# A change to a kernel

A Trainium2 kernel in Tile. Each change is traced through the code before it is run; then its result is given, and at the end why.

## The inputs

From the reference program:

~~~python
D_MODEL = 2048
BATCH = 1
SEQ = 256
DEPTH = 2
N_A_LAYERS = DEPTH // 2
N_B_LAYERS = DEPTH - N_A_LAYERS
N_META = 16
D_FF = 4 * D_MODEL
GDN_HEAD_DIM = 128
GDN_QK_HEADS = D_MODEL // 128
GDN_V_HEADS = 2 * GDN_QK_HEADS
GDN_QK_DIM = GDN_QK_HEADS * GDN_HEAD_DIM
GDN_V_DIM = GDN_V_HEADS * GDN_HEAD_DIM
GDN_CONV_DIM = 2 * GDN_QK_DIM + GDN_V_DIM
GDN_IN_DIM = GDN_CONV_DIM + GDN_V_DIM + 2 * GDN_V_HEADS
GDN_CONV_K = 4
CHUNK = 64
DIFF_HEADS = D_MODEL // 256
DIFF_QK_DIM = 128
DIFF_V_DIM = 2 * DIFF_QK_DIM
DIFF_Q_DIM = DIFF_HEADS * 2 * DIFF_QK_DIM
DIFF_KV_DIM = DIFF_Q_DIM + DIFF_HEADS * DIFF_V_DIM
ROT_DIM = DIFF_QK_DIM // 4
ROPE_THETA = 500000.0
Q_BLOCK = 128
EPS = 1e-6
kernel_name = 'yoco_gdn_diffattn_hybrid'
_drawn_inputs = setup_inputs
def setup_inputs(seed: int = 0) -> dict:
    key = jax.random.key(seed)
    ks = jax.random.split(key, 17)
    f32 = jnp.float32
    def dense(k, shape, fan_in):
        return jax.random.normal(k, shape, f32) * fan_in ** -0.5
    def gain(k, shape):
        return 1.0 + 0.05 * jax.random.normal(k, shape, f32)
    x = jax.random.normal(ks[0], (BATCH, SEQ, D_MODEL), f32)
    meta_tokens = jax.random.normal(ks[1], (N_META, D_MODEL), f32)
    norm_gains = gain(ks[2], (DEPTH, 4, D_MODEL))
    mlp_w_up = dense(ks[3], (DEPTH, D_MODEL, D_FF), D_MODEL)
    mlp_w_down = dense(ks[4], (DEPTH, D_FF, D_MODEL), D_FF)
    gdn_w_in = dense(ks[5], (N_A_LAYERS, D_MODEL, GDN_IN_DIM), D_MODEL)
    gdn_conv_w = dense(ks[6], (N_A_LAYERS, GDN_CONV_K, GDN_CONV_DIM), GDN_CONV_K)
    gdn_a_log = jnp.log(jax.random.uniform(ks[7], (N_A_LAYERS, GDN_V_HEADS), f32, 1.0, 16.0))
    dt = jnp.exp(jax.random.uniform(ks[8], (N_A_LAYERS, GDN_V_HEADS), f32,
                                    math.log(1e-3), math.log(1e-1)))
    gdn_dt_bias = dt + jnp.log(-jnp.expm1(-dt))
    gdn_o_norm = gain(ks[9], (N_A_LAYERS, GDN_HEAD_DIM))
    gdn_w_out = dense(ks[10], (N_A_LAYERS, GDN_V_DIM, D_MODEL), GDN_V_DIM)
    kv_norm = gain(ks[11], (D_MODEL,))
    w_kv = dense(ks[12], (D_MODEL, DIFF_KV_DIM), D_MODEL)
    diff_w_q = dense(ks[13], (N_B_LAYERS, D_MODEL, DIFF_Q_DIM), D_MODEL)
    diff_lambda = 0.1 * jax.random.normal(ks[14], (N_B_LAYERS, 4, DIFF_QK_DIM), f32)
    diff_subln = gain(ks[15], (N_B_LAYERS, DIFF_V_DIM))
    diff_w_o = dense(ks[16], (N_B_LAYERS, DIFF_HEADS * DIFF_V_DIM, D_MODEL), DIFF_HEADS * DIFF_V_DIM)
    return {'x': x, 'meta_tokens': meta_tokens, 'norm_gains': norm_gains,
            'mlp_w_up': mlp_w_up, 'mlp_w_down': mlp_w_down,
            'gdn_w_in': gdn_w_in, 'gdn_conv_w': gdn_conv_w, 'gdn_a_log': gdn_a_log,
            'gdn_dt_bias': gdn_dt_bias, 'gdn_o_norm': gdn_o_norm, 'gdn_w_out': gdn_w_out,
            'kv_norm': kv_norm, 'w_kv': w_kv, 'diff_w_q': diff_w_q, 'diff_lambda': diff_lambda,
            'diff_subln': diff_subln, 'diff_w_o': diff_w_o}
def setup_inputs(seed=0):
    import zlib
    import numpy as np
    out = dict(_drawn_inputs(seed))
    spreads = {}
    factors = {'diff_lambda': 14.21}
    for name, (base, spread) in spreads.items():
        noise = np.random.default_rng([zlib.crc32(name.encode()), seed]).standard_normal(out[name].shape)
        drawn = base * np.exp(spread * noise) if base else spread * noise
        out[name] = __import__('jax').numpy.asarray(drawn.astype(out[name].dtype))
    for name, factor in factors.items():
        out[name] = (out[name] * factor).astype(out[name].dtype)
    return out
~~~

## The kernel

This version passes the check below. Parts that the changes do not touch are left out, as marked.

~~~python
import heapq
import math
from contextlib import ExitStack
import concourse.bass as bass
import concourse.tile as tile
from concourse import mybir
from concourse._compat import with_exitstack
from concourse.masks import make_identity
F32 = mybir.dt.float32
F32R = mybir.dt.float32r
I32 = mybir.dt.int32
AF = mybir.ActivationFunctionType
ALU = mybir.AluOpType
AX = mybir.AxisListType
P = 128
D = 2048
KT = D // P
HD = D // 2
NM = 16
SEQ = 256
L = SEQ + NM
EPS = 1e-6
CH = [(0, 128), (128, 128), (256, 16)]
NB = 8
# ... lines 25 to 29 left out
TQ = HB * NM
# ... lines 31 to 57 left out
class Flow:
    def __init__(self):
        self.now, self.n, self.heap = 0.0, 0, []
    def add(self, gen, wait=0.0):
        self.n += 1
        heapq.heappush(self.heap, (self.now + wait, self.n, gen))
        self.tick(0.0)
    def step(self):
        due, _, gen = heapq.heappop(self.heap)
# ... lines 67 to 71 left out
    def tick(self, dt):
        end = self.now + dt
        while self.heap and self.heap[0][0] <= end:
            self.step()
        self.now = end
    def until(self, done):
        while not done():
            self.step()
@with_exitstack
def trunk(ctx: ExitStack, tc: tile.TileContext, a):
    nc = tc.nc
    const = ctx.enter_context(tc.tile_pool(name="const", bufs=1))
    wpool = ctx.enter_context(tc.tile_pool(name="wpool", bufs=3))
    accp = ctx.enter_context(tc.tile_pool(name="accp", bufs=1))
    xpool = ctx.enter_context(tc.tile_pool(name="xpool", bufs=1))
    npool = ctx.enter_context(tc.tile_pool(name="npool", bufs=2))
# ... lines 88 to 101 left out
    ring = {"held": [], "row": [], "i": 0, "pools": [wpool] * 3, "spare": []}
    flow = Flow()
    halves_of, kept = {}, []
    def halves_tile(pool, tag):
        ring[tag] = ring.get(tag, -1) + 1
# ... lines 107 to 118 left out
    def load_w(src, how=None, raw=None):
        raw = load_raw(src, raw)
        his, los = [], []
        with tc.high_priority() if how is None else ExitStack():
            for q in range(2):
                part = raw[:, q * HD:(q + 1) * HD]
# ... lines 125 to 132 left out
                upper = nc.scalar.activation(hi, part, AF.Copy)
                way = "v" if how is None else how[q]
                if way == "held":
                    if ring["square"].ins.engine == upper.ins.engine:
                        in_order(upper, ring["square"])
                    ring["held"].append((lo, part, hi))
                else:
                    eng = nc.gpsimd if way == "g" else nc.vector
                    inst = eng.tensor_tensor(lo, part, hi.bitcast(F32), ALU.subtract)
# ... lines 142 to 146 left out
    def mm3(ps, hi, lo, w0, xh, xl, nk, k0, N, part=slice(None), after=None, pair=True):
        both = halves_of[id(xh)] if pair and 2 * N <= 512 else None
        for k in range(nk)[part]:
# ... lines 150 to 152 left out
            if both is not None:
# ... lines 154 to 156 left out
                one = nc.tensor.matmul(ps[:, :2 * N].rearrange("p (t n) -> p t n", t=2), wh, both[:, :, k0 + k, :N],
# ... lines 158 to 160 left out
                ring["mm"] = one
            else:
                one = nc.tensor.matmul(ps[:, :N], wh, rh, start=(k == 0), stop=False)
                nc.tensor.matmul(ps[:, :N], wl, rh, start=False, stop=False)
                ring["mm"] = nc.tensor.matmul(ps[:, :N], wh, rl, start=False, stop=(k == nk - 1))
            if k == 0 and after is not None:
                in_order(one, after)
            flow.tick(3 * N / 2400.0)
    def whole(out, ps, N, pair=True):
# ... lines 170 to 172 left out
        return nc.scalar.copy(out, ps[:, :N])
    def in_order(inst, last):
        tc.add_manual_dep(inst.ins, last.ins.name, NOSYNC, reason="order")
    def warm(bank, n, after):
        for _ in range(n):
            inst = nc.tensor.matmul(bank[:, 512 - P:], ident, ident, start=True, stop=True)
# ... lines 179 to 188 left out
    def add_ss(ss, src, m, N, eng, bank=None):
        if m == 0:
            ss.append(npool.tile([P, L], F32, tag="ss", name="ss", bufs=1))
            return [nc.scalar.activation(ss[0][:, :N], src, AF.Square)]
# ... lines 193 to 196 left out
        if m < KT - NSQ or eng is nc.gpsimd or bank is not None:
            one = nc.scalar.activation(sq[:, :N], src, AF.Square)
        else:
            one = nc.vector.tensor_tensor(sq[:, :N], src, src, ALU.mult)
            eng = nc.vector
        if m == KT - 1:
            ss.append(sq)
            return [one]
        return [one, eng.tensor_tensor(ss[0][:, :N], ss[0][:, :N], sq[:, :N], ALU.add)]
    def squares(m, N, ss, acc, gi, after=None, bank=None):
# ... lines 207 to 209 left out
        if m < PRE[gi // 2]:
            nc.scalar.activation(acc[:, m, :N], acc[:, m, :N], AF.Copy, scale=gains[:, gi, m:m + 1])
        if after is not None and m > 0:
            tc.add_manual_dep(inst, after.ins.name, NOSYNC, reason="order")
    ALL, LATE = CH, CH[:2]
    def token_means(ss, at, pool, e=None, after=None, idle=None):
        n = len(at)
        pst = pool.tile([P, 512], F32, tag="s", name="pst")
        last = nc.tensor.matmul(pst[:, :n], ident, (eps if e is None else e)[:, :n], start=True, stop=False)
        if after is not None or "mm" in ring:
            in_order(last, ring["mm"] if after is None else after)
        for i, part in enumerate(ss):
# ... lines 222 to 228 stand in the diff
        ring["pst"] = last
        return pst[:, :n]
    def token_rstd(x):
        return rsqrt(x, "rsn", [P, x.shape[1]])
    def new_rows(pool):
        return pool.tile([P, 512], F32, tag="s", name="psr")
    def to_rows(y, at, psr, after=None):
# ... lines 236 to 242 stand in the diff
        return psr
    def rows_copy(psr):
        r = ring["p"].tile([P, L], F32, tag="rstd", name="rstd", bufs=1)
        nc.scalar.copy(r, psr[:, :L])
        return r
    def split_scaled(hi, lo, src, g):
        nc.scalar.activation(hi, src, AF.Copy, scale=g)
        nc.vector.scalar_tensor_tensor(lo, src, g, hi.bitcast(F32), ALU.mult, ALU.subtract)
    def load_const(name, shape):
# ... lines 252 to 259 left out
    xt = x0.tile([P, KT, L], F32, name="xt")
# ... lines 261 to 263 left out
    ident = const.tile([P, P], F32, name="ident")
    make_identity(nc, ident)
    inv = const.tile([P, 1], F32, name="inv")
    nc.gpsimd.memset(inv, 1.0 / D)
# ... lines 268 to 273 left out
    one = tri[:, P - 1:P]
# ... lines 275 to 278 left out
    nc.sync.dma_start(abias, a["abias"].broadcast_to([P, 2, 32]))
    xh, xl = halves_tile(xpool, "x2")
    r0 = npool.tile([P, L], F32, tag="ss", name="r0", bufs=1)
    unscaled = {}
    with tc.tile_pool(name="ps0", bufs=2, space=bass.MemoryType.PSUM) as ps0:
# ... lines 284 to 286 left out
        sq4 = [v0.tile([P, 4, L], F32, tag="sq4", name="sq4", bufs=4) for _ in quarters]
        with tc.high_priority():
            for i, q in enumerate(quarters):
                nc.scalar.activation(sq4[i], xt[:, q, :], AF.Square)
# ... lines 291 to 296 left out
        def plain(m, ks):
            for k in ks:
# ... lines 299 to 306 left out
        with tc.high_priority():
            psr = to_rows(y, ALL, new_rows(ps0))
            nc.scalar.copy(r0, psr[:, :L])
            for q in quarters:
                nc.vector.tensor_tensor(xt[:, q, :], xg[:, q, :], psr[:, None, :L].broadcast_to([P, 4, L]), ALU.mult)
                nc.scalar.copy(xh[:, q, :], xt[:, q, :])
# ... lines 313 to 316 left out
    with tc.tile_pool(name="lam", bufs=1) as lp:
        lamb = lp.tile([P, 4, P], F32, name="lamb")
        nc.sync.dma_start(lamb, a["lamb"].broadcast_to([P, 4, P]))
# ... lines 320 to 337 left out
    pss = ctx.enter_context(tc.tile_pool(name="pss", bufs=8 - PSM, space=bass.MemoryType.PSUM))
# ... lines 339 to 349 left out
    def add_normed(ss, N, gi, nxt, e=None, out=None):
        with tc.high_priority():
            at = ALL if N == L else LATE
            r1 = new_rows(pss)
            y = token_rstd(token_means(ss, at, pss, e, ring["mm"], r1))
            to_rows(y, at, r1, ring["pst"])
        groups, sums = GROUPS if out is None else GROUPS_OUT, {}
        if out is not None:
            for m in ONPE_OUT:
                sums[m] = psm.tile([P, 512], F32, tag="m", name="ps_sum")[:, :N]
                in_order(nc.tensor.matmul(sums[m], ident, hT[:, m, L - N:], start=True, stop=False), ring["psr"])
# ... lines 361 to 370 left out
        def gained(m):
            put("a", nc.scalar.activation(acc[:, m, :N], acc[:, m, :N], AF.Copy, scale=gains[:, gi, m:m + 1]))
        def scaled(m):
# ... lines 374 to 380 left out
            put("v", nc.vector.tensor_tensor(ts["tile"][:, m % 4:m % 4 + n, :N], acc[:, m:m + n, :N],
                                             r1[:, None, :N].broadcast_to([P, n, N]), ALU.mult))
        def added(m):
            key, eng = ("v", nc.vector) if m in (ONDVE if out is None else ONDVE_OUT) else ("g", nc.gpsimd)
            h = hT[:, m, t0:]
            if m in sums:
                nc.tensor.matmul(sums[m], ident, ts[m][:, :N], start=False, stop=True)
                put("a", nc.scalar.copy(h, sums[m]))
            else:
                put(key, eng.tensor_tensor(h, h, ts[m][:, :N], ALU.add))
            if nxt is not None:
# ... lines 392 to 394 left out
                else:
                    xs[m] = pss.tile([P, 512], F32, tag="s", name="x_ps")[:, :L - s0]
                    put("a", nc.scalar.activation(xs[m], hT[:, m, s0:], AF.Copy, scale=gains[:, g, m:m + 1]))
                    put("a", nc.scalar.copy(hi[:, m, :L - s0], xs[m]))
# ... lines 399 to 413 left out
        for m in range(KT + 2):
# ... lines 415 to 422 left out
            if m == HELD and ring["held"]:
                lo, part, hi = ring["held"].pop(0)
                put("v", nc.vector.tensor_tensor(lo, part, hi.bitcast(F32), ALU.subtract))
# ... lines 426 to 438 left out
        return halves_tile(xpool, "x2")
    def mlp(layer, N, xh, xl, ahead):
        at = ALL if N == L else LATE
        e = npool.tile([P, len(at)], F32, tag="eps_q2", name="eps_q2")
        NP_ = 8
        def eps_q2(ss):
            q2 = token_means(ss, at, pss)
            nc.scalar.activation(e, q2, AF.Square, scale=EPS ** 0.5)
            yield
        flow.add(stream_squares(N, eps_q2))
        yh, yl = new_y()
        def up(p):
            for i in range(8):
# ... lines 452 to 457 left out
                mm3(ps, hi, lo, 0, xh, xl, KT, 0, N, after=warm(ps, WARM[2], ring["psr"]) if p + i == 0 else None,
# ... lines 459 to 461 left out
                if pair and 2 * N <= 512:
                    nc.scalar.copy(v[:, :N], ps[:, N:2 * N])
                    nc.vector.tensor_tensor(v[:, :N], v[:, :N], ps[:, :N], ALU.add)
                    nc.vector.scalar_tensor_tensor(v[:, :N], v[:, :N], 0.0, v[:, :N], ALU.max, ALU.mult)
                    nc.scalar.copy(yh[:, q, :N], v[:, :N])
                else:
                    nc.scalar.activation(v[:, :N], ps[:, :N], AF.Relu)
                    nc.scalar.activation(yh[:, q, :N], v[:, :N], AF.Square)
# ... lines 470 to 496 left out
    wide_raw = xpool.tile([P, 2 * KT * L + EDGE], F32, tag="x2", name="wide_raw")
# ... lines 498 to 504 left out
    add_normed(ssm, L, 3, (qh, ql, 4, NM), e)
# ... lines 506 to 508 left out
    add_normed(ssm, SEQ, 5, (xh, xl, 6, NM))
# ... lines 510 to 512 left out
def gdn(ctx, tc, a, e):
# ... lines 514 to 516 left out
    psk = ctx.enter_context(tc.tile_pool(name="psk", bufs=PSK, space=bass.MemoryType.PSUM))
    ident, one, tri, gdnc, onorm, abias = (e[k] for k in ("ident", "one", "tri", "gdnc", "onorm", "abias"))
    load_w, mm3, rsqrt, xh, xl, new_acc, ssm = (e[k] for k in ("load_w", "mm3", "rsqrt", "xh", "xl", "new_acc", "ssm"))
    squares, flow, r0 = e["squares"], e["flow"], e["r0"]
    gc = ctx.enter_context(tc.tile_pool(name="gc", bufs=1))
# ... lines 522 to 526 left out
        ps = psm.tile([P, 512], F32, tag="m", name="ps_in")
        mm3(ps, hi, lo, 0, xh, xl, KT, 0, L)
        return ps
    gt = ctx.enter_context(tc.tile_pool(name="gt", bufs=2))
    LATE = CH[:2]
    gk = ctx.enter_context(tc.tile_pool(name="gk", bufs=4))
    def work(name):
        return gt.tile([P, HB, P], F32, tag="g1", name=name, bufs=G1)
    def gate_tile(name):
        return work(name).rearrange("p h i -> p (h i)")[:, :L]
    nat = gc.tile([P, 3, 64], F32, name="ba_nat")
    nc.vector.memset(nat[:, 2, :], 0.0)
    gnat, ngG, eG, neG, eGL, eLast = (
        gc.tile([P, 2, 3, 32] if i == 0 else [P, 3, 32], F32, name=name)
        for i, name in enumerate(("gnat", "ngG", "eG", "neG", "eGL", "eLast")))
# ... lines 542 to 555 stand in the diff
        nc.scalar.activation(nea, alog, AF.Exp)
        nc.vector.tensor_tensor(gn, gn, dtb, ALU.add)
        nc.vector.scalar_tensor_tensor(u, gn, -1.0, gn, ALU.mult, ALU.max)
        nc.scalar.activation(u, u, AF.Exp, scale=-1.0)
        nc.vector.tensor_scalar(bt, bt, -1.0, 87.0, ALU.mult, ALU.min)
        nc.scalar.activation(bt, bt, AF.Exp)
        nc.vector.tensor_scalar(s, u, 2.0, None, ALU.add)
        nc.vector.reciprocal(s, s)
        nc.vector.tensor_tensor(s, s, u, ALU.mult)
        nc.vector.tensor_tensor(s2, s, s, ALU.mult)
# ... lines 566 to 574 left out
        nc.sync.dma_start(b_dram, bt[:NM, 2, :])
# ... lines 576 to 579 left out
        for c, (o, n) in enumerate(CH):
            nc.tensor.matmul(pgv[:, 0, c, :], tri, gn[:, c, :], start=True, stop=True)
            nc.tensor.matmul(pgv[:, 1, c, :], one.broadcast_to([P, P]), gn[:, c, :], start=True, stop=True)
            nc.tensor.matmul(pr[:32, o:o + n], gn[:n, c, :], tri[:n, :n], start=True, stop=True)
        nc.scalar.copy(gnat, pgv)
        rows = gate_tile("g_rows")[:32]
        nc.scalar.copy(rows, pr[:32, :L])
        nc.sync.dma_start(g_dram, rows)
        by_head = lambda t: t.rearrange("i (b h) -> h i b", h=HB)
        for h in range(HB):
            nc.sync.dma_start(beta3[NM * h:NM * h + NM], by_head(b_dram)[h])
            for t in range(2):
                q = TQ * t + NM * h
                nc.sync.dma_start(G3[q:q + NM], g_dram[:, 256:L].rearrange("(b h) i -> h i b", h=HB)[h])
# ... lines 594 to 600 left out
        nc.scalar.activation(eG3, G3, AF.Exp)
        nc.vector.tensor_scalar(neG3, eG3, -1.0, None, ALU.mult)
        nc.vector.tensor_scalar(G3, G3, -1.0, None, ALU.mult)
        gated.append(True)
    G3, eG3, neG3 = (gc.tile([P, NB], F32, name=name) for name in ("G3", "eG3", "neG3"))
    beta3 = gc.tile([TQ, NB], F32, name="beta3")
    b_dram = dram.tile([NM, 32], F32, name="b_dram", bufs=1)
    g_dram = dram.tile([32, L], F32, name="g_dram", bufs=1)
    flow.add(decays(proj(96)))
    gain_h = gc.tile([P, 1], F32, name="gain_h")
# ... lines 611 to 618 stand in the diff
        ac = gt.tile([P, L], F32, tag="g272", name="cv_a", bufs=GB)
        x = ps
        if m in unscaled:
            x = gt.tile([P, L], F32, tag="g272", name="cv_x", bufs=GB)
            nc.vector.tensor_tensor(x, ps[:, :L], r0, ALU.mult)
        nc.scalar.activation(ac, x[:, :L], AF.Copy, scale=gdnc[:, m, 3:4])
        for j in (2, 1, 0):
            sh = 3 - j
            nc.vector.scalar_tensor_tensor(ac[:, sh:], x[:, :L - sh], gdnc[:, m, j:j + 1], ac[:, sh:],
                                           ALU.mult, ALU.add)
        th = ps[:, :L]
        nc.scalar.activation(th, ac, AF.Tanh, scale=0.5)
        nc.vector.scalar_tensor_tensor(out, th, 1.0, ac, ALU.add, ALU.mult)
    def forward(na, xt):
        parts, w, n = xt.shape
        tmp = gt.tile([parts, w, n], F32, tag="fw_t", name="fw_t", bufs=1)
        for i in range(1, n):
            b = na[:, None, 0:i + 1, i].broadcast_to([parts, w, i + 1])
            nc.vector.tensor_tensor(tmp[:, :, 0:i + 1], xt[:, :, 0:i + 1], b, ALU.mult)
            nc.vector.tensor_reduce(xt[:, :, i], tmp[:, :, 0:i + 1], AX.X, ALU.add)
# ... lines 639 to 645 stand in the diff
        kn = g["kn"] = gk.tile([P, 2, 2, P], F32, tag="kn", name="kn", bufs=2)
        def stats(h, t):
            yield SLACKST
            pk = psk.tile([P, 512], F32, tag="k", name="ps_kn")
            for c, (o, n) in enumerate(LATE):
                nc.tensor.transpose(pk[:n, c * P:(c + 1) * P], kq[:, h, t, o:o + n], ident)
            if t == 0:
                nc.scalar.copy(kn[:, :, h, :], pk[:, :256].rearrange("p (c d) -> p c d", d=P))
            for c, (o, n) in enumerate(LATE):
                sq = gt.tile([P, P], F32, tag="dec", name="sqk", bufs=2)
                i = 4 * (1 - t) + 2 * c + h
                nc.scalar.activation(sq[:n], pk[:n, c * P:(c + 1) * P], AF.Square, accum_out=st[:n, i:i + 1])
            if (h, t) == (1, 0):
                yield from products(b, g, st)
        for h in range(2):
            for t, m in ((1, 2 * b + h), (0, 16 + 2 * b + h)):
                ps = proj(m)
                conv_silu(ps, m, kq[:, h, t, :])
                flow.add(stats(h, t))
        return g
    def products(b, g, st):
        kq, prev = g["kq"], g["prev"]
        while not gated or prev and not prev["laid"]:
            yield 1.0
        kc = gk.tile([P, 2, HB, NM], F32, tag="kc", name="kc", bufs=1)
        for t in range(2):
            nc.scalar.copy(kc[:, t].rearrange("p (h r) i -> p h r i", r=2),
                           kq[:, :, t, 256:L][:, :, None, :].broadcast_to([P, 2, 2, NM]))
        kc = kc.rearrange("p t h i -> p (t h i)")
        yield UGAP
        pk = psk.tile([P, 512], F32, tag="k", name="ps_kn")
        nc.tensor.transpose(pk[:, :P], kc, ident)
        sq = gt.tile([P, P], F32, tag="dec", name="sqk", bufs=2)
        nc.scalar.activation(sq, pk[:, :P], AF.Square, accum_out=st[:, 8:9])
        nc.vector.tensor_scalar(st, st, 4 * EPS, None, ALU.add)
        rs = rsqrt(st, "rsg", [P, 9])
        rq = g["rq"] = gk.tile([P, 9], F32, tag="sc_rq", name="sc_rq", bufs=2)
        negc = gk.tile([P, 9], F32, tag="sc_nc", name="sc_nc", bufs=2)
        sup = g["sup"] = gk.tile([P, 2, 2, 2], F32, tag="sc_sup", name="sc_sup", bufs=2)
        nk = g["nk"] = gk.tile([P, 5], F32, tag="sc_nk", name="sc_nk", bufs=2)
        r2 = gt.tile([P, 5], F32, tag="r2", name="r2")
        nc.vector.reciprocal(r2, st[:, 4:9])
        by_pair = lambda t: t.rearrange("p (c h) -> p c h", h=2)[:, :, :, None].broadcast_to([P, 2, 2, 2])
# ... lines 689 to 691 left out
        nc.vector.scalar_tensor_tensor(negc[:TQ, 8:9], beta3[:, b:b + 1], -1.0, r2[:TQ, 4:5], ALU.mult, ALU.mult)
# ... lines 693 to 696 left out
        gb = gt.tile([P, HB, L], F32, tag="gb", name="gb", bufs=1)
        nc.sync.dma_start(gb, g_dram[None, HB * b:HB * b + HB, :].broadcast_to([P, HB, L]))
        gbm = gb[:, :, 0:256].rearrange("p h (c i) -> p h c i", i=P)
        nc.gpsimd.affine_select(gbm, gbm, pattern=[[0, HB], [0, 2], [1, P]], base=0, channel_multiplier=-1,
                                compare_op=ALU.is_ge, fill=NEG)
        gb3 = gb[:TQ, :, 256:L]
        nc.gpsimd.affine_select(gb3, gb3, pattern=[[NM, HB], [1, NM]], base=0, channel_multiplier=-1,
                                compare_op=ALU.is_ge, fill=NEG)
        nc.gpsimd.affine_select(gb3, gb3, pattern=[[-NM, HB], [0, NM]], base=0, channel_multiplier=1,
                                compare_op=ALU.is_ge, fill=NEG)
        scr = dram.tile([2, HB, 8, NM, NM], F32, name="scr")
        scr3 = dram.tile([HB, NM, NM], F32, name="scr3")
        UA = g["UA"] = []
        for c, (o, n) in enumerate(CH):
# ... lines 711 to 720 stand in the diff
                                               dec[:, None, :].broadcast_to([TQ, 2, TQ]), ALU.mult, ALU.mult)
                yield UGAP
                for h in range(HB):
                    q = slice(NM * h, NM * h + NM)
                    nc.sync.dma_start(scr3[h], ua[q, 0, q])
                break
            ua = gk.tile([P, HB, 2, P], F32, tag="UA", name="UA", bufs=3)
            UA.append(ua)
            for h in range(2):
                pu = psk.tile([P, 512], F32, tag="k", name="ps_u")
                pu_v = pu[:n, 0:2 * n].rearrange("p (t i) -> p t i", t=2)
                nc.tensor.matmul(pu_v, kq[:, h, 0, o:o + n], kq[:, h, :, o:o + n], start=True, stop=True)
                for r in range(2):
                    hv = 2 * h + r
                    dec = gt.tile([P, P], F32, tag="dec", name="dec", bufs=2)
                    nc.scalar.activation(dec[:n, :n], gb[:n, hv, o:o + n], AF.Exp,
                                         bias=ngG[:n, c, HB * b + hv:HB * b + hv + 1])
                    nc.vector.scalar_tensor_tensor(ua[:, hv], pu_v, negc[:n, 4 * c + hv:4 * c + hv + 1],
                                                   dec[:n, None, :n].broadcast_to([n, 2, n]), ALU.mult, ALU.mult)
                yield UGAP
            for bl in range(8):
                q = slice(NM * bl, NM * bl + NM)
                nc.sync.dma_start(scr[c, :, bl].rearrange("h j i -> j h i"), ua[q, :, 0, q])
            below(ua, NM)
        g["laid"] = True
        while prev and not prev["free"]:
# ... lines 747 to 749 left out
        while g["values"] < HB:
            yield 1.0
        yield from core(b, g)
    def below(ua, n):
        um = ua[:, :, 0, :].rearrange("p h (b i) -> p h b i", i=n)
        nc.gpsimd.affine_select(um, um, pattern=[[0, HB], [n, P // n], [0, n]], base=-1, channel_multiplier=-1,
                                compare_op=ALU.is_ge, fill=0.0)
    def solve(scr, scr3):
        nb = 2 * HB * 8
        na = gt.tile([nb + HB, NM, NM], F32, tag="na", name="na", bufs=1)
        xt = gt.tile([nb + HB, NM, NM], F32, tag="xt", name="xt", bufs=1)
        diag = lambda t: t.rearrange("p j i -> p (j i)")[:, 0:NM * NM:NM + 1]
# ... lines 762 to 767 left out
        scr2 = dram.tile([nb, NM, NM], F32, name="scr2")
        scr4 = dram.tile([HB, NM, NM], F32, name="scr4")
        nc.sync.dma_start(scr2, xt[:nb])
        nc.sync.dma_start(scr4, xt[nb:])
        for bl in range(8):
            q = slice(NM * bl, NM * bl + NM)
            nc.sync.dma_start(DT[q, :, :, q].rearrange("p c h j -> p (c h) j"),
                              scr2.rearrange("(x b) m j -> b m x j", b=8)[bl])
        for h in range(HB):
            q = slice(NM * h, NM * h + NM)
            nc.sync.dma_start(DT3[q, q], scr4[h])
    def values(b, g):
        nv = g["nv"] = []
        def turned(hv, vt):
            yield SLACK
            while "nk" not in g or g["prev"] and g["prev"]["chunk"] < 2:
                yield 1.0
            if not nv:
                nv.extend(gk.tile([P, HB, P], F32, tag="nv", name="nv", bufs=2) for _ in LATE)
                nv.append(gk.tile([TQ, P], F32, tag="nv3", name="nv3", bufs=2))
            pv = psk.tile([P, 512], F32, tag="k", name="ps_v")
            for c, (o, n) in enumerate(LATE):
                nc.tensor.transpose(pv[:n, c * P:(c + 1) * P], vt[:, o:o + n], ident)
            if hv == HB - 1:
                nc.tensor.transpose(pv[:TQ, 256:384], g["vc"].rearrange("p h i -> p (h i)"), ident)
                nc.scalar.activation(nv[2], pv[:TQ, 256:384], AF.Copy, scale=g["nk"][:TQ, 4:5])
            for c, (o, n) in enumerate(LATE):
                i = 2 * c + hv // 2
                nc.scalar.activation(nv[c][:n, hv], pv[:n, c * P:(c + 1) * P], AF.Copy, scale=g["nk"][:n, i:i + 1])
            g["values"] += 1
        for hv in range(HB):
            m = 32 + HB * b + hv
            ps = proj(m)
            flow.until(lambda: g["values"] >= hv - 1)
            vt = gt.tile([P, L], F32, tag="vt", name="vt", bufs=2)
            conv_silu(ps, m, vt)
            if hv == 0:
                g["vc"] = gt.tile([P, HB, NM], F32, tag="vc", name="vc", bufs=2)
            nc.scalar.copy(g["vc"][:, hv], vt[:, 256:L])
            flow.add(turned(hv, vt))
    def gates(b, g):
        oT = g["oT"] = gk.tile([P, HB, L], F32, tag="oT", name="oT", bufs=LAG + 1)
        for hv in range(HB):
            ps = proj(64 + HB * b + hv)
            t = gt.tile([P, L], F32, tag="g272", name="zt", bufs=GB)
            nc.scalar.activation(t, ps[:, :L], AF.Tanh, scale=0.5)
            nc.vector.scalar_tensor_tensor(oT[:, hv], t, 1.0, ps[:, :L], ALU.add, ALU.mult)
            g["gates"] += 1
    def core(b, g):
        kq, kn, UA, nv, rq, sup = (g[k] for k in ("kq", "kn", "UA", "nv", "rq", "sup"))
        def bank(name):
            t = psc.tile([P, 512], F32, tag="c", name=name)
            return t, t.rearrange("p (h i) -> p h i", h=HB)
        def turned(c, o, n, ov):
            while g["gates"] < HB:
                yield 1.0
# ... lines 824 to 830 stand in the diff
            t = oT[:, :, o:o + n]
            nc.vector.scalar_tensor_tensor(t, pT[:, :HB * n].rearrange("p (h i) -> p h i", h=HB), gain_h, t,
                                           ALU.mult, ALU.mult)
            if c == len(CH) - 1:
                g["done"] = True
            yield
        step = STEP7[0] if b == NB - 1 else STEP
        outs = []
        ms = gt.tile([P, 9], F32, tag="o_ms", name="o_ms")
        nc.vector.memset(ms, 1.0)
# ... lines 841 to 843 left out
        def merge(c):
            us = work("us")
            nc.gpsimd.affine_select(us.rearrange("p h (b i) -> p h b i", i=32),
                                    UA[c][:, :, 0, :].rearrange("p h (b i) -> p h b i", i=32),
                                    pattern=[[0, HB], [-32, 4], [0, 32]], base=0, channel_multiplier=1,
                                    compare_op=ALU.is_ge, fill=0.0)
            below(UA[c], 32)
# ... lines 851 to 853 left out
            _, pE = bank("ps_e")
# ... lines 855 to 857 left out
            nc.scalar.copy(ae, pE)
            yield step
            _, pD = bank("ps_d")
# ... lines 861 to 867 left out
            _, pN = bank("ps_n")
            for hv in range(HB):
                nc.tensor.matmul(pN[:, hv], dn[:, hv], UA[c][:, hv, 0, :], start=True, stop=True)
            NT = work("NT")
            nc.scalar.copy(NT, pN)
# ... lines 873 to 875 left out
        flow.add(merge(1), step)
        S = None
        for c, (o, n) in enumerate(CH):
            if c == 0:
                R = nv[0]
            elif c == 1:
                pS, pSv = bank("ps_ks")
                pQ, pQv = bank("ps_qs")
                for t, ps in enumerate((pS, pQ)):
                    for h in range(2):
                        nc.tensor.matmul(ps[:, 256 * h:256 * h + 256], kq[:, h, t, o:o + n], S[:, 2 * h:2 * h + 2, :],
                                         start=True, stop=True)
                R = work("R")
                for hv in range(HB):
                    nc.vector.scalar_tensor_tensor(R[:, hv], pSv[:, hv], neG[:, c, HB * b + hv:HB * b + hv + 1],
                                                   nv[c][:, hv], ALU.mult, ALU.add)
# ... lines 892 to 919 stand in the diff
                dt, NT = merged[c]
                def apply(x):
                    _, pa = bank("ps_a")
                    for hv in range(HB):
                        nc.tensor.matmul(pa[:, hv], NT[:, hv], x[:, hv], start=True, stop=True)
                    return pa
                if c > 0:
                    yield step
                p1 = apply(R)
                t1 = work("t1")
                nc.scalar.copy(t1, p1)
# ... lines 931 to 933 left out
                nc.vector.tensor_tensor(z, R, p2, ALU.add)
# ... lines 935 to 938 left out
                _, pw = bank("ps_w")
                for hv in range(HB):
                    nc.tensor.matmul(pw[:n, hv], dt[:, hv, :], z[:n, hv], start=True, stop=True)
                ws = work("ws")
                for hv in range(HB):
                    nc.scalar.activation(ws[:, hv], pw[:, hv], AF.Copy, scale=sup[:, c, hv // 2, hv % 2:hv % 2 + 1])
                w = work("w")
                nc.scalar.copy(w[:n], pw[:n])
# ... lines 947 to 951 left out
                S2 = gt.tile([P, HB, P], F32, tag="S", name="S")
                if c == 0:
                    nc.scalar.copy(S2, pS2v)
# ... lines 955 to 959 left out
                _, po = bank("ps_o")
                for hv in range(HB):
                    nc.tensor.matmul(po[:n, hv], UA[c][:, hv, 1, :], w[:n, hv], start=True, stop=True)
                if c == 0:
                    ov = work("ov")
                    nc.scalar.activation(ov, po, AF.Copy, scale=-1.0)
                else:
                    for hv in range(HB):
                        nc.vector.scalar_tensor_tensor(ov[:n, hv], ov[:n, hv], eG[:n, c, HB * b + hv:HB * b + hv + 1],
                                                       po[:n, hv], ALU.mult, ALU.subtract)
                for hv in range(HB):
                    nc.scalar.activation(po[:n, hv], ov[:n, hv], AF.Square, accum_out=ms[:n, HB * c + hv:HB * c + hv + 1])
            outs.append((c, o, n, ov))
            if b == NB - 1 or c == len(CH) - 1:
                cols = slice(HB * outs[0][0], min(9, HB * (c + 1)))
                mc, rqc = ms[:, cols], rq[:, cols]
                k = cols.stop - cols.start
                nc.vector.tensor_tensor(mc, mc, rqc, ALU.mult)
                nc.vector.tensor_tensor(mc, mc, rqc, ALU.mult)
                nc.vector.tensor_scalar(mc, mc, 1.0 / P, EPS, ALU.mult, ALU.add)
                ri = rsqrt(mc, "rso%d" % k, [P, k])
# ... lines 981 to 987 stand in the diff
                    flow.add(turned(cc, oo, nn, ot), STEP7[1] if b == NB - 1 else OTURN + TGAP * i)
                outs = []
            g["chunk"] = c + 1
            yield step
    def halves(g):
        while not g["done"]:
            yield 1.0
        oT = g["oT"]
        oh = gt.tile([P, HB, L], F32R, tag="oh", name="oh", bufs=1)
        ol = gt.tile([P, HB, L], F32R, tag="ol", name="ol", bufs=1)
        for hv in range(HB):
            nc.scalar.copy(oh[:, hv, :], oT[:, hv])
# ... lines 1000 to 1002 left out
    def gate_out(b, g):
        if b == 0:
            flow.add(halves(g))
        flow.until(lambda: "halves" in g)
        oh, ol = g["halves"]
        for mq in range(4):
            hi, lo = load_w(a["w_out"][b, mq])
            for j in range(4):
# ... lines 1011 to 1013 left out
                with tc.high_priority():
                    if b == 0:
                        nc.scalar.copy(acc[:, m, :], ps[:, :L])
                    else:
                        added = e["ring"]["sum"] = nc.vector.tensor_tensor(acc[:, m, :], acc[:, m, :], ps[:, :L], ALU.add)
# ... lines 1019 to 1023 left out
        if b + 1 < NB:
            flow.add(halves(gs[b + 1]))
    acc = None
    gs = []
    for b in range(NB):
        if b > 1:
            flow.until(lambda: gs[b - 2]["done"])
        gs.append(keys(b))
        if b == 1:
            gates(b, gs[b])
        values(b, gs[b])
        if b == NB - 1:
            gates(b - 1, gs[b - 1])
        if b >= NB - HOLD and b >= LAG:
            gate_out(b - LAG, gs[b - LAG])
        if b not in (1, NB - 2):
            gates(b, gs[b])
        if b == 0:
            acc = new_acc()
        if b < NB - HOLD and b >= LAG:
            gate_out(b - LAG, gs[b - LAG])
    for b in range(NB - LAG, NB):
        gate_out(b, gs[b])
    return acc
def attention(tc, a, e):
    nc = tc.nc
    npool, psm, pss, qpool = (e[k] for k in ("npool", "psm", "pss", "qpool"))
    ident, subln, nlam, new_y, wide, narrow, wstack = (
        e[k] for k in ("ident", "subln", "nlam", "new_y", "wide", "narrow", "wstack"))
    split_scaled, gains, hT, ring, row_tile = (e[k] for k in ("split_scaled", "gains", "hT", "ring", "row_tile"))
# ... lines 1054 to 1056 left out
    flow, new_x = e["flow"], e["new_x"]
    NH = 8
    W1 = NM + P
# ... lines 1060 to 1071 left out
    def project(src, xh, xl, N, ready=None, first=False, how=None, pair=True):
        hi, lo = ready or load_w(src, how)
        ps = psm.tile([P, 512], F32, tag="m", name="ps_at")
        mm3(ps, hi, lo, 0, xh, xl, KT, 0, N, after=e["warm"](ps, WARM[2], ring["psr"]) if first else None,
# ... lines 1076 to 1078 left out
    def normed(ss):
        y = token_rstd(token_means(ss, ALL + [(NM, P), (NM + P, P)], pss))
# ... lines 1081 to 1089 left out
    flow.add(e["stream_squares"](L, normed))
    qTs = []
    for m in range(KT):
        qT = row_tile("qT")[:, :SEQ]
        ps = project(a["w_q"][m], qh, ql, SEQ, e["ahead"][m] if m < LEAD else None, m == 0,
                     ("v", "v") if m < CALM else None, m >= LEAD)
        whole(qT, ps, SEQ, m >= LEAD)
        rope(qT, NM)
        qTs.append(qT)
    flow.until(lambda: not flow.heap)
    narrow(wstack)
    astack = ExitStack()
    at = astack.enter_context(tc.tile_pool(name="at", bufs=2))
    mask = at.tile([P, L], F32, name="mask", bufs=1)
    nc.gpsimd.memset(mask, 0.0)
    nc.gpsimd.affine_select(mask, mask, pattern=[[-1, L]], base=W1, channel_multiplier=1,
                            compare_op=ALU.is_ge, fill=NEG)
# ... lines 1107 to 1112 stand in the diff
            flow.add(block(h, qt, kT, vn), qt * QGAP)
    def block(h, qt, kT, vn):
        W = W1 + P * qt
        at_ = []
        for mp in range(2):
            psc = pss.tile([P, 512], F32, tag="s", name="ps_sc")
            nc.tensor.matmul(psc[:, :W], qTs[2 * h + mp][:, qt * P:(qt + 1) * P], kT[:, mp, :W], start=True, stop=True)
            sm = at.tile([P, L], F32, tag="sm", name="sm", bufs=4)
            nc.vector.tensor_tensor(sm[:, :W], psc[:, :W], mask[:, L - W:], ALU.add)
            mx = at.tile([P, 1], F32, tag="mx", name="mx")
            nc.vector.tensor_reduce(mx, sm[:, :W], AX.X, ALU.max, negate=True)
            nc.vector.tensor_tensor(mx, mx, rq[:, qt:qt + 1], ALU.mult)
            sume = at.tile([P, 1], F32, tag="sume", name="sume")
            nc.scalar.activation(sm[:, :W], sm[:, :W], AF.Exp, scale=rq[:, qt:qt + 1], bias=mx, accum_out=sume)
            rs = at.tile([P, 1], F32, tag="rs", name="rs", bufs=4)
            nc.vector.reciprocal(rs, sume)
            at_.append((sm, rs))
        (p0, r0), (p1, r1) = at_
        nc.vector.tensor_scalar(p1[:, :W], p1[:, :W], r1, nlam, ALU.mult, ALU.mult)
        nc.vector.scalar_tensor_tensor(p0[:, :W], p0[:, :W], r0, p1[:, :W], ALU.mult, ALU.add)
        yield ASTEP[0]
        pa = pss.tile([P, 512], F32, tag="s", name="ps_at_t")
# ... lines 1135 to 1148 stand in the diff
        ms = at.tile([P, 2], F32, tag="ms", name="ms")
        nc.scalar.activation(junk, ov, AF.Square, accum_out=ms[:, 0:1])
        nc.vector.tensor_scalar(ms[:, 0:1], ms[:, 0:1], 1.0 / 256, EPS, ALU.mult, ALU.add)
        ri = rsqrt(ms[:, 0:1], "rsa", [P, 1])
        nc.vector.tensor_scalar(ov, ov, ri, None, ALU.mult)
        yield ASTEP[2]
        pT = pss.tile([P, 512], F32, tag="s", name="ps_ot")
        for half in range(2):
            nc.tensor.transpose(pT[:, half * P:(half + 1) * P], ov[:, half * P:(half + 1) * P], ident)
        for half in range(2):
            m = 2 * h + half
            q = slice(half * P, (half + 1) * P)
            t = slice(qt * P, (qt + 1) * P)
            g = subs[:, half:half + 1]
# ... lines 1163 to 1170 stand in the diff
        q = slice(half * P, (half + 1) * P)
        nc.scalar.copy(vn[:, 0:2, q], pv[:, 0:256].rearrange("p (c d) -> p c d", d=P))
        nc.scalar.copy(vn[:NM, 2, q], pv[:NM, 256:384])
    for h in range(NH):
        kT = at.tile([P, 2, L], F32, tag="kT", name="kT")
        for mp in range(2):
# ... lines 1177 to 1189 stand in the diff
        ring["spare"] += [(t[:, 2 * i * HD:(2 * i + 1) * HD], t[:, (2 * i + 1) * HD:(2 * i + 2) * HD]) for i in range(2)]
    ssm = []
    def product(m, part=slice(None), opened=None):
        hi, lo, ps = opened or (*load_w(a["w_o"][m]), psm.tile([P, 512], F32, tag="m", name="ps_wo"))
        mm3(ps, hi, lo, 0, oh, ol, KT, 0, SEQ, part, pair=m < KT - 1)
        return hi, lo, ps
    def finish(m, opened):
        ps = opened[-1]
        ring["sum"] = whole(acc[:, m, :SEQ], ps, SEQ, m < KT - 1)
        squares(m, SEQ, ssm, acc, 5)
    early = [product(m, slice(0, KT - 2)) for m in range(EARLY)]
    flow.until(lambda: not flow.heap)
# ... lines 1202 to 1218 left out
def layout(inputs):
# ... lines 1220 to 1225 left out
    inv = np.float32(500000.0) ** (-np.arange(0, 32, 2, dtype=np.float32) / np.float32(32))
    ang = inv[:, None] * pos[None, :]
    c, s = np.cos(ang), np.sin(ang)
    return {
# ... lines 1230 to 1238 left out
        "eye16": np.repeat(np.eye(16, dtype=np.float32).reshape(4, 1, 4, 16), 4, axis=1).reshape(NM, 4, NM),
# ... lines 1240 to 1263 left out
~~~

## The check

Each version is built for the chip and then run in the instruction-level simulator with its race detector on. The run must end, and the outputs must be finite and agree with the reference within bounds. A version can fail by a data race, a semaphore race, a deadlock, NaN or inf, wrong values, a read of memory that it has not written, or a refusal by the build. The simulator fills memory that was never written with NaN and refuses most reads of bytes that still belong to an earlier tile. Tile gives a tile its slot at its first write; tiles of one tag take their slots in the order in which the code first writes them, while other ready work may be reordered; a deadlock over slots is found when the kernel is built.

## Change 1, to the kernel above

~~~diff
--- before.py
+++ after.py
@@ -222,7 +222,7 @@
             if after is not None and i == len(ss) - 1:
                 last = warm(idle, WARM[0], last)
             for c, (o, w) in reversed(list(enumerate(at))):
-                one = nc.tensor.matmul(pst[:w, c:c + 1], part[:, o:o + w], inv, start=False,
+                one = nc.tensor.matmul(pst[:, c:c + 1], part[:, o + w - P:o + w], inv, start=False,
                                        stop=(i == len(ss) - 1 and c == 0))
                 in_order(one, last)
                 last = one
@@ -236,7 +236,7 @@
         if after is not None:
             after = warm(psr, WARM[1], after)
         for c, (o, w) in enumerate(at):
-            ring["psr"] = one = nc.tensor.matmul(psr[:, o:o + w], y[:w, c:c + 1].broadcast_to([w, P]), ident[:w, :w],
+            ring["psr"] = one = nc.tensor.matmul(psr[:, o:o + w], y[:, c:c + 1].broadcast_to([P, P]), ident[:, P - w:],
                                                  start=True, stop=True)
             if after is not None:
                 in_order(one, after)
@@ -542,14 +542,14 @@
     beta = nat[:, :, 0:32]
     gated = []
     def decays(ps):
-        ba = gate_tile("ba")[:64]
-        nc.vector.tensor_tensor(ba, ps[:64, :L], r0[:64], ALU.mult)
+        ba = gate_tile("ba")
+        nc.vector.tensor_tensor(ba, ps[:, :L], r0, ALU.mult)
         yield GATES[0]
         pt = psk.tile([P, 512], F32, tag="k", name="ps_ba")
         for c, (o, n) in enumerate(CH):
-            nc.tensor.transpose(pt[:n, 64 * c:64 * c + 64], ba[:, o:o + n], ident[:64, :64])
-        nc.scalar.copy(nat[:, 0:2, :], pt[:, 0:128].rearrange("p (c h) -> p c h", h=64))
-        nc.scalar.copy(nat[:NM, 2, :], pt[:NM, 128:192])
+            nc.tensor.transpose(pt[:n, P * c:P * c + P], ba[:, o:o + n], ident)
+        nc.scalar.copy(nat[:, 0:2, :], pt[:, 0:2 * P].rearrange("p (c h) -> p c h", h=P)[:, :, 0:64])
+        nc.scalar.copy(nat[:NM, 2, :], pt[:NM, 2 * P:2 * P + 64])
         bt, gn = nat[:, :, 0:32], nat[:, :, 32:64]
         dtb, alog = (abias[:, None, i, :].broadcast_to([P, 3, 32]) for i in range(2))
         u, s, s2, nea = (work(name)[:, 0:3, 0:32] for name in ("sp_u", "sp_s", "sp_s2", "nea"))
@@ -611,8 +611,10 @@
     nc.vector.tensor_scalar(gain_h, onorm, 0.5, None, ALU.mult)
     DT = gc.tile([P, 2, HB, P], F32, name="DT")
     nc.vector.memset(DT, 0.0)
-    DT3 = gc.tile([TQ, TQ], F32, name="DT3")
-    nc.vector.memset(DT3, 0.0)
+    DT3, R3, ov3 = (gc.tile([P, P], F32, name=name) for name in ("DT3", "R3", "ov3"))
+    UA3s = [gc.tile([P, 2, TQ], F32, name="UA3") for _ in range(2)]
+    for t in (DT3, R3, ov3, *UA3s):
+        nc.vector.memset(t, 0.0)
     KQ3 = gc.tile([P, 2, 2 * TQ + TQ - NM], F32, name="KQ3")
     nc.vector.memset(KQ3, 0.0)
     def conv_silu(ps, m, out):
@@ -639,7 +641,7 @@
     def heads(t, b):
         return t[:, :, HB * b:HB * b + HB].rearrange("p c (h r) -> p c h r", r=2)
     def keys(b):
-        g = {"done": False, "free": False, "laid": False, "gates": 0, "values": 0, "chunk": 0,
+        g = {"done": False, "free": False, "laid": False, "third": False, "gates": 0, "values": 0, "chunk": 0,
              "prev": gs[-1] if gs else None}
         st = gt.tile([P, 9], F32, tag="st", name="st")
         kq = g["kq"] = gk.tile([P, 2, 2, L], F32, tag="kq", name="kq", bufs=2)
@@ -711,10 +713,12 @@
             while prev and prev["chunk"] < min(c, 1):
                 yield 1.0
             if c == 2:
-                ua = gk.tile([TQ, 2, TQ], F32, tag="UA3", name="UA3", bufs=2)
+                assert b < 2 or gs[b - 2]["third"]
+                ua = UA3s[b % 2]
                 UA.append(ua)
+                ua = ua[:TQ]
                 pu = psk.tile([P, 512], F32, tag="k", name="ps_u")
-                nc.tensor.matmul(pu[:TQ, :P], kc[:, :TQ], kc, start=True, stop=True)
+                nc.tensor.matmul(pu[:, :P], kc, kc, start=True, stop=True)
                 dec = gt.tile([P, P], F32, tag="dec", name="dec", bufs=2)[:TQ, :TQ]
                 nc.scalar.activation(dec.rearrange("p (h i) -> p h i", i=NM), gb3, AF.Exp, bias=G3[:TQ, b:b + 1])
                 nc.vector.scalar_tensor_tensor(ua, pu[:TQ, :P].rearrange("p (t i) -> p t i", t=2), negc[:TQ, 8:9],
@@ -824,7 +828,8 @@
             oT = g["oT"]
             pT = psc.tile([P, 512], F32, tag="c", name="ps_ot")
             if c == 2:
-                nc.tensor.transpose(pT[:, :TQ], ov[TQ:, 0, :], ident[TQ:, TQ:])
+                nc.tensor.transpose(pT[:, :P], ov, ident)
+                pT = pT[:, TQ:]
             else:
                 for hv in range(HB):
                     nc.tensor.transpose(pT[:, hv * n:(hv + 1) * n], ov[:n, hv], ident[:n, :n])
@@ -892,28 +897,29 @@
                 ov = work("ov")
                 nc.scalar.copy(ov, pQv)
             else:
+                while g["prev"] and not g["prev"]["done"]:
+                    yield 1.0
                 nc.scalar.copy(KQ3[:, :, TQ - NM:].rearrange("p h (t x) -> p h t x", t=2)[:, :, :, 0:n], kq[:, :, :, o:o + n])
                 pS, _ = bank("ps_ks")
                 for hv in range(HB):
                     w0 = TQ - NM - NM * hv
                     nc.tensor.matmul(pS[:, :P], KQ3[:, hv // 2, w0:w0 + P], S[:, hv, :], start=(hv == 0), stop=(hv == HB - 1))
-                few = lambda name: gt.tile([P, 1, P], F32, tag="g3", name=name, bufs=3)
-                R = few("R3")
-                nc.vector.scalar_tensor_tensor(R[:TQ, 0], pS[:TQ, :P], neG3[:TQ, b:b + 1], nv[2], ALU.mult, ALU.add)
-                ov = few("ov3")
-                nc.scalar.copy(ov[TQ:, 0], pS[TQ:, :P])
+                R, ov = R3, ov3
+                nc.vector.scalar_tensor_tensor(R[:TQ], pS[:TQ, :P], neG3[:TQ, b:b + 1], nv[2], ALU.mult, ALU.add)
+                nc.scalar.copy(ov[TQ:], pS[TQ:, :P])
                 yield step
                 pw, _ = bank("ps_w")
-                nc.tensor.matmul(pw[:TQ, :P], DT3, R[:TQ, 0], start=True, stop=True)
+                nc.tensor.matmul(pw[:, :P], DT3, R, start=True, stop=True)
                 g["free"] = True
-                w = few("w3")
-                nc.scalar.copy(w[:TQ, 0], pw[:TQ, :P])
+                w = gt.tile([P, P], F32, tag="g3", name="w3", bufs=1)
+                nc.scalar.copy(w, pw[:, :P])
                 yield step
                 po, _ = bank("ps_o")
-                nc.tensor.matmul(po[:, :P], UA[2].rearrange("p t i -> p (t i)"), w[:TQ, 0], start=True, stop=True)
-                nc.vector.scalar_tensor_tensor(ov[TQ:, 0], ov[TQ:, 0], eG3[TQ:, b:b + 1], po[TQ:, :P],
+                nc.tensor.matmul(po[:, :P], UA[2].rearrange("p t i -> p (t i)"), w, start=True, stop=True)
+                g["third"] = True
+                nc.vector.scalar_tensor_tensor(ov[TQ:], ov[TQ:], eG3[TQ:, b:b + 1], po[TQ:, :P],
                                                ALU.mult, ALU.subtract)
-                nc.scalar.activation(po[TQ:, :P], ov[TQ:, 0], AF.Square, accum_out=ms[TQ:, 8:9])
+                nc.scalar.activation(po[TQ:, :P], ov[TQ:], AF.Square, accum_out=ms[TQ:, 8:9])
             if c < 2:
                 while c not in merged:
                     yield 1.0
@@ -981,7 +987,7 @@
                 nc.vector.tensor_tensor(ri, ri, rqc, ALU.mult)
                 for i, (cc, oo, nn, ot) in enumerate(outs):
                     if cc == 2:
-                        nc.scalar.activation(ot[TQ:, 0], ot[TQ:, 0], AF.Copy, scale=ri[TQ:, k - 1:k])
+                        nc.scalar.activation(ot[TQ:], ot[TQ:], AF.Copy, scale=ri[TQ:, k - 1:k])
                     else:
                         for hv in range(HB):
                             nc.scalar.activation(ot[:, hv], ot[:, hv], AF.Copy, scale=ri[:, HB * i + hv:HB * i + hv + 1])
@@ -1107,6 +1113,11 @@
     subs = at.tile([P, 2], F32, name="subs", bufs=1)
     nc.vector.tensor_scalar(subs, subln, 1.0 - LAMBDA_INIT, None, ALU.mult)
     oh, ol = new_y()
+    aTs = [at.tile([P, 3, P], F32, name="aT", bufs=1) for _ in range(2)]
+    vns = [at.tile([P, 3, 256], F32, name="vn", bufs=1) for _ in range(2)]
+    for t in (*aTs, *vns):
+        nc.gpsimd.memset(t[:, 2, :], 0.0)
+    used = [0] * NH
     def head(h, kT, vn):
         yield SLACK
         for qt in range(2):
@@ -1135,14 +1146,17 @@
         ks = [(0, 128), (128, 16)] if qt == 0 else CH
         for i, (o, n) in enumerate(ks):
             nc.tensor.transpose(pa[:n, i * P:(i + 1) * P], p0[:, o:o + n], ident)
-        aT = at.tile([P, 3, P], F32, tag="aT", name="aT")
+        assert h == 0 or used[h - 1] > qt
+        aT = aTs[qt]
         nf = len(ks) - 1
         nc.scalar.copy(aT[:, 0:nf, :], pa[:, 0:nf * P].rearrange("p (c d) -> p c d", d=P))
-        nc.scalar.copy(aT[:NM, nf, :], pa[:NM, nf * P:(nf + 1) * P])
+        nc.scalar.copy(aT[:NM, 2, :], pa[:NM, nf * P:(nf + 1) * P])
         yield ASTEP[1]
         po = pss.tile([P, 512], F32, tag="s", name="ps_o")
         for i, (o, n) in enumerate(ks):
-            nc.tensor.matmul(po[:, 0:256], aT[:n, i, :], vn[:n, o // P, :], start=(i == 0), stop=(i == len(ks) - 1))
+            nc.tensor.matmul(po[:, 0:256], aT[:, i if n == P else 2, :], vn[:, o // P, :], start=(i == 0),
+                             stop=(i == len(ks) - 1))
+        used[h] += 1
         ov = at.tile([P, 256], F32, tag="ov", name="ov")
         nc.scalar.copy(ov, po[:, :256])
         junk = at.tile([P, 256], F32, tag="junk", name="junk", bufs=1)
@@ -1163,8 +1177,9 @@
             nc.scalar.activation(oh[:, m, t], pT[:, q], AF.Copy, scale=g)
             nc.vector.scalar_tensor_tensor(ol[:, m, t], pT[:, q], g, oh[:, m, t].bitcast(F32),
                                            ALU.mult, ALU.subtract)
-    def turned(vt, vn, half):
+    def turned(h, vt, vn, half):
         yield SLACK
+        assert h < 2 or used[h - 2] == 2
         pv = pss.tile([P, 512], F32, tag="s", name="ps_v")
         for c, (o, n) in enumerate(CH):
             nc.tensor.transpose(pv[:n, c * P:(c + 1) * P], vt[:, o:o + n], ident)
@@ -1177,13 +1192,13 @@
             ps = project(a["w_kv"][2 * h + mp], xh, xl, L)
             nc.scalar.copy(kT[:, mp, :], ps[:, :L])
             rope(kT[:, mp, :], 0)
-        vn = at.tile([P, 3, 256], F32, tag="vn", name="vn")
+        vn = vns[h % 2]
         flow.add(head(h, kT, vn))
         for half in range(2):
             ps = project(a["w_kv"][16 + 2 * h + half], xh, xl, L)
             vt = at.tile([P, L], F32, tag="vt", name="vt")
             nc.scalar.copy(vt, ps[:, :L])
-            flow.add(turned(vt, vn, half))
+            flow.add(turned(h, vt, vn, half))
     ring["spare"] = [None] * RING
     for t in new_x():
         t = t.rearrange("p k l -> p (k l)")
~~~

### Trace

Step 1. The hunks, in order.
- `token_means`: the output becomes `pst[:, c:c+1]` and the stationary operand `part[:, o + w - P:o + w]`.
- `to_rows`: `y[:, c:c+1]` on 128 partitions against `ident[:, P - w:]`.
- `decays`: `ba` grows from 64 to 128 partitions; `pt` uses 384 columns instead of 192.
- `gdn` constants: `DT3` becomes [P, P]; new `R3`, `ov3` and a list `UA3s` of two tiles, all in pool `gc`; memsets on all of them.
- `keys`: a host flag `third`.
- `products`, c == 2: `UA3s[b % 2]` replaces the rotating tag "UA3" with bufs=2; `pu` gets 128 rows.
- `core.turned`: a full transpose of `ov`, then `pT[:, TQ:]`.
- `core`, c == 2: a host wait on `prev["done"]`, shared `R3` and `ov3`, and `w3` in tag "g3" with bufs=1.
- `ri` scaling: `ot[TQ:]` indexing.
- `attention`: lists `aTs` and `vns`, two tiles each in pool `at` with bufs=1; memsets, `used` and asserts.

Step 2. Does `token_means` keep its values? For (0,128) and (128,128) the slice is 0:128 and 128:256, as before. For (256,16) it is 144:272, so tokens 256..271 land on partitions 112..127 of column 2. The opening matmul covers `pst[:, :n]` on all partitions, so the accumulation has its start. The two extra entries (16,128) and (144,128) in `normed` give unchanged slices. With N = 256, `at` is LATE and nothing beyond column 255 is read.

Step 3. Does `to_rows` follow the new placement? out[m, j] = sum over k of y[k] * ident[k, 112 + j] = y[112 + j], which is token 256 + j, written to `psr[:, 256:272]`. For w = 128, `ident[:, 0:]` is the whole matrix. The `e` tile comes out of `token_means` in the same layout, so the later use as epsilon agrees. These two hunks are consistent.

Step 4. `decays`. The `ps` of block 96 comes from `plain`, which writes `unscaled[96][:, :L]`, L = 272 columns, on all 128 rows. Rows 64..127 come from the padding of weight block 96, whose layout lines are left out; the copies take only columns 0:64 of each 128, and 256:320 for c == 2, so those rows never reach `nat`. Transposes write `pt` up to column 384, inside one 2 KiB bank. Column block 1 on 128 rows and block 2 on 16 rows are read exactly where written.

Step 5. The zero-padded third chunk. `R3` rows 64..127 stay zero after the memset, since only `R[:TQ]` is written. `DT3` is zero outside its 16x16 blocks. `pw[:, :P]` is then 128 finite rows, with 64..127 zero, and `w` is fully written. `UA[2]` as the full tile has rows 64..127 zero, so `po` adds nothing extra. `ov3` rows 0..63 are zero; the transpose puts rows 64..127 in columns 64..127, and `pT[:, TQ:]` selects them. The values would be right.

Step 6. Host waits. `while g["prev"] and not g["prev"]["done"]` in `core(b)`: done of b-1 needs `gates(b-1)`. For b = 7, `gates(b - 1, ...)` is called after `values(7)`, and `turned` in `values` needs only `chunk` >= 2 of block 6, set before its third chunk. `keys(b)` is preceded by `flow.until(... gs[b - 2]["done"])`, and done comes after `third`, so the assert on `third` holds. No Python loop here starves.

Step 7. Where do the two `UA3s` tiles live? The line is `UA3s = [gc.tile([P, 2, TQ], F32, name="UA3") for _ in range(2)]`, with `gc` opened by `tc.tile_pool(name="gc", bufs=1)`. There is no tag and no bufs argument. An untagged tile takes its name as tag, and tiles of one tag share the pool's `bufs` slots. Other untagged `gc` tiles, among them `G3`, `eG3`, `neG3`, `DT3`, `R3`, `ov3`, have different names, so each has its own slot. The two "UA3" tiles have one name and one slot between them. The removed line had `tag="UA3", name="UA3", bufs=2`.

Step 8. Follow that slot.
- `nc.vector.memset(t, 0.0)` for `UA3s[0]` is its first write and takes the slot.
- The memset of `UA3s[1]` is the next first write in that tag. It needs the slot, which frees after every accessor of `UA3s[0]`: the products and output matmuls of b = 0, 2, 4 and 6.

Could the b = 2 accessors run before the second memset by reordering? The b = 2 matmul `nc.tensor.matmul(po[:, :P], UA[2]..., w, ...)` needs `w3` of b = 2. That has tag "g3" with bufs=1, so it needs the `w3` of b = 1 released. Its reader is the b = 1 output matmul, which also reads `UA3s[1]`, and that is written only after its memset. So memset(UA3s[1]) waits for the b = 2 matmul, which waits for the b = 1 matmul, which waits for memset(UA3s[1]). `ov3` closes a second cycle in the same way, since b = 2 overwrites it after the b = 1 readers. No reordering removes this.

Step 9. The same shape in attention: `aTs = [at.tile([P, 3, P], F32, name="aT", bufs=1) for _ in range(2)]` and `vns` likewise. `aTs[0]` is memset and used by every head for qt = 0; `aTs[1]` needs the same slot at its memset. `vns[1]` cannot be filled for head 1 until `vns[0]` is done with head 6, while PSUM tiles and `kT` (two slots) rotate in head order through head 1. That is a second, later deadlock of the same kind.

Step 10. Other attention lines. `aT[:, 2, :]` rows 16..127 are zeroed by the memset and index `i if n == P else 2` picks the block that holds 16 rows; for qt = 0 the short block is `vn[:, 1]`, whose rows 16..127 are real values times zeros. The values agree. Whether the `used` asserts hold depends on SLACK, QGAP and ASTEP, which are left out.

Step 11. Weighing. The arithmetic of the padding is sound and the operands are legal. The certain fault on every schedule is the slot cycle on tag "UA3" with one buffer, repeated for "aT" and "vn". It rests on name serving as default tag. The forecast is a deadlock over slots found at build.

Verdict before the run: it deadlocks (chance of passing: 20 in 100).

### Result

The version deadlocked.

~~~text
DeadlockException: Deadlock detected!
Tile wide_raw_12417 (needed by I-12428, InstDMACopy from kernel.py::117) is waiting for a slot of tag 'x2' of pool 'xpool' (bufs=1); all of that tag's slots are held by x2_112.
Tile UA3_269 (needed by I-274, InstMemset from kernel.py::617) is waiting for a slot of tag 'UA3' (without tag= or offset=, a tile's tag is its name) of pool 'gc' (bufs=1); all of that tag's slots are held by UA3_268.
Tile xt_3423 (needed by I-3424, InstMemset from kernel.py::766) is waiting for a slot of tag 'xt' (without tag= or offset=, a tile's tag is its name) of pool 'gt' (bufs=1); all of that tag's slots are held by xt_2329.
Tile gb_4598 (needed by I-4599, InstDMACopy from kernel.py::700) is waiting for a slot of tag 'gb' (without tag= or offset=, a tile's tag is its name) of pool 'gt' (bufs=1); all of that tag's slots are held by gb_2989.
Tile o_ms_5506 (needed by I-5507, InstMemset from kernel.py::845) is waiting for a slot of tag 'o_ms' (without tag= or offset=, a tile's tag is its name) of pool 'gt' (bufs=2); all of that tag's slots are held by o_ms_2778, o_ms_4003.
Tile ps_u_3202 (needed by I-3203, InstMatmult from kernel.py::736) is waiting for a slot of tag 'k' of pool 'psk' (bufs=2); all of that tag's slots are held by ps_u_1991, ps_u_3194.
Tile UA_3193 (needed by I-3198, InstTensorScalarPtr from kernel.py::742) is waiting for a slot of tag 'UA' (without tag= or offset=, a tile's tag is its name) of pool 'gk' (bufs=3); all of that tag's slots are held by UA_1799, UA_1928, UA_3002.
Tile dec_3199 (needed by I-3200, InstActivation from kernel.py::740) is waiting for a slot of tag 'dec' (without tag= or offset=, a tile's tag is its name) of pool 'gt' (bufs=2); all of that tag's slots are held by dec_1993, dec_3196.
[cut]
~~~

## Trying a fix

Steps 7 to 9 found this fault. The second message line has the memset of `UA3_269` waiting on the slot of tag 'UA3' in pool 'gc' (bufs=1), held by `UA3_268`. Each pair needs two slots; `aT` and `vn` in `at` carry the same slip.

~~~diff
--- before.py
+++ after.py
@@ -613,5 +613,5 @@
     nc.vector.memset(DT, 0.0)
     DT3, R3, ov3 = (gc.tile([P, P], F32, name=name) for name in ("DT3", "R3", "ov3"))
-    UA3s = [gc.tile([P, 2, TQ], F32, name="UA3") for _ in range(2)]
+    UA3s = [gc.tile([P, 2, TQ], F32, name="UA3", bufs=2) for _ in range(2)]
     for t in (DT3, R3, ov3, *UA3s):
         nc.vector.memset(t, 0.0)
@@ -1114,6 +1114,6 @@
     nc.vector.tensor_scalar(subs, subln, 1.0 - LAMBDA_INIT, None, ALU.mult)
     oh, ol = new_y()
-    aTs = [at.tile([P, 3, P], F32, name="aT", bufs=1) for _ in range(2)]
-    vns = [at.tile([P, 3, 256], F32, name="vn", bufs=1) for _ in range(2)]
+    aTs = [at.tile([P, 3, P], F32, name="aT", bufs=2) for _ in range(2)]
+    vns = [at.tile([P, 3, 256], F32, name="vn", bufs=2) for _ in range(2)]
     for t in (*aTs, *vns):
         nc.gpsimd.memset(t[:, 2, :], 0.0)
~~~

With two slots per tag, every second memset takes a free slot, and the later accesses are ordered as uses of live tiles, so the printed cycles vanish. The `gc` pool grows by 512 bytes per partition for the second `UA3`; `aT` and `vn` return to the count of two that the kernel had. The space total is not printed. A cycle over `w3` with bufs=1 seems unlikely, because the third chunks run in block order. Space is the main risk. Chance of passing: 77 in 100.

The patched version passed the check.

The pass confirms that two slots per name remove the build's deadlock, and that the added space fits. The patched version was not run on a chip. The patch cures the fault and adds no order. It gives up no part of the change, only the space of the second slots. The hunk for `aT` and `vn` was not run alone, so that those lines fail by themselves is not proven.

## Why change 1 failed

The deciding rule is that two tiles alive together need two slots under their tag. Where neither `tag=` nor `offset=` is given, the tag is the name, as the message states, and a tile made without `bufs` takes the pool's count. A list keeps both tiles in use through all the blocks, but it adds no slot.

Before the change, `tag="UA3", name="UA3", bufs=2` with a fresh tile per block protected the same use. In attention, a fresh `aT` and `vn` were taken from the pool's two slots.

On a chip. The build stops while the instructions are being ordered, so no program exists and nothing reaches a chip.

The trace in hindsight. The forecast was right. Steps 7 and 8 decided it: one name, one slot, and a second memset that waits for the block 6 uses of the first tile. The cycle through `w3` recounts correctly. Step 8's second cycle, through `ov3`, is given without the link that would close it: the output matmul of block 2 reads `UA[2]` and `w`, and `w` comes from `DT3` and `R3`, so by its operands that matmul does not wait for the overwrite of `ov3`. Such a cycle has to run through the slots of other tiles, such as the PSUM banks of tag "c": the slot of block 2's `ps_ks` frees only after the copy into `ov3`, and later output matmuls on `UA3s[0]` need slots of that tag.

The message settles the doubt left in step 11, that the name serves as the tag. Step 9's second fault was mended in the same patch, so no run shows it as a separate failure. Step 4 rested on a left-out layout for the padding rows, and step 10 left the `used` asserts open because the delays are not printed. The pass of the patched version settles both for the build and the simulator.

To carry over. When rotating tiles are replaced by a list of long-lived tiles made in a comprehension, count the distinct tags, the name standing in where no tag is given, against the slots: two tiles that live together under one tag with `bufs=1` deadlock if the first one's later uses depend on the second.
